# A change to a kernel

A Trainium2 kernel in raw Bass. Each change is traced through the code before it is run; then its result is given, and at the end why.

## The inputs

From the reference program:

~~~python
D_MODEL = 1024
BATCH = 1
SEQ = 128
DEPTH = 1
DEC_BATCH = 1
DEC_SEQ = 512
PAST_LEN = 128
GRID_W = 64
HEAD_DIM = 64
N_HEADS_A = D_MODEL // 2 // HEAD_DIM
N_KV_A = N_HEADS_A // 4
N_HEADS_B = D_MODEL // 2 // HEAD_DIM
N_KV_B = N_HEADS_B // 4
Q_A_W = N_HEADS_A * HEAD_DIM
KV_A_W = N_KV_A * HEAD_DIM
Q_B_W = N_HEADS_B * HEAD_DIM
KV_B_W = N_KV_B * HEAD_DIM
IN_W = Q_A_W + 2 * KV_A_W + Q_B_W + 2 * KV_B_W
MIX_W = Q_A_W + Q_B_W
BLOCK = 128
WINDOW = 128
ROPE_THETA = 10000.0
N_EXPERTS = 16
CAPACITY_FACTOR = 2
D_FF_EXPERT = D_MODEL
N_MOD = 6
EPS = 1e-6
NEG_INF = -1e30
kernel_name = 'hybrid_dit_prefix_gqa_swa_ec_moe_step'
_drawn_inputs = setup_inputs
def setup_inputs(seed: int = 0) -> dict:
    key = jax.random.key(seed)
    ks = jax.random.split(key, 24)
    f32 = jnp.float32
    def nrm(k, shape, scale=1.0):
        return jax.random.normal(k, shape, f32) * scale
    def gain(k, shape):
        return 1.0 + 0.05 * jax.random.normal(k, shape, f32)
    return {
        'x_prompt': nrm(ks[0], (BATCH, SEQ, D_MODEL)),
        'x_sample': nrm(ks[1], (DEC_BATCH, DEC_SEQ, D_MODEL)),
        'cache_a_k': nrm(ks[2], (DEC_BATCH, DEPTH, PAST_LEN, N_KV_A, HEAD_DIM)),
        'cache_a_v': nrm(ks[3], (DEC_BATCH, DEPTH, PAST_LEN, N_KV_A, HEAD_DIM)),
        'cache_b_k': nrm(ks[4], (DEC_BATCH, DEPTH, PAST_LEN, N_KV_B, HEAD_DIM)),
        'cache_b_v': nrm(ks[5], (DEC_BATCH, DEPTH, PAST_LEN, N_KV_B, HEAD_DIM)),
        'c': nrm(ks[6], (DEC_BATCH, D_MODEL)),
        'c_ctx': nrm(ks[7], (D_MODEL,)),
        'w_ada': nrm(ks[8], (DEPTH, D_MODEL, N_MOD * D_MODEL), 0.5 * D_MODEL ** -0.5),
        'b_ada': nrm(ks[9], (DEPTH, N_MOD * D_MODEL), 0.02),
        'g_pre_attn': gain(ks[10], (DEPTH, D_MODEL)),
        'w_in': nrm(ks[11], (DEPTH, D_MODEL, IN_W), D_MODEL ** -0.5),
        'g_qa': gain(ks[12], (DEPTH, HEAD_DIM)),
        'g_ka': gain(ks[13], (DEPTH, HEAD_DIM)),
        'sink_b': nrm(ks[14], (DEPTH, N_HEADS_B), 0.5),
        'w_out': nrm(ks[15], (DEPTH, MIX_W, D_MODEL), MIX_W ** -0.5),
        'g_post_attn': gain(ks[16], (DEPTH, D_MODEL)),
        'g_pre_ffn': gain(ks[17], (DEPTH, D_MODEL)),
        'w_router': nrm(ks[18], (DEPTH, D_MODEL, N_EXPERTS), D_MODEL ** -0.5),
        'w_gate': nrm(ks[19], (DEPTH, N_EXPERTS, D_MODEL, D_FF_EXPERT), D_MODEL ** -0.5),
        'w_up': nrm(ks[20], (DEPTH, N_EXPERTS, D_MODEL, D_FF_EXPERT), D_MODEL ** -0.5),
        'w_down': nrm(ks[21], (DEPTH, N_EXPERTS, D_FF_EXPERT, D_MODEL), D_FF_EXPERT ** -0.5),
        'g_post_ffn': gain(ks[22], (DEPTH, D_MODEL)),
    }
def setup_inputs(seed=0):
    import zlib
    import numpy as np
    out = dict(_drawn_inputs(seed))
    spreads = {}
    factors = {'g_qa': 3.173, 'sink_b': 8.0, 'g_post_ffn': 4.092}
    for name, (base, spread) in spreads.items():
        noise = np.random.default_rng([zlib.crc32(name.encode()), seed]).standard_normal(out[name].shape)
        drawn = base * np.exp(spread * noise) if base else spread * noise
        out[name] = jnp.asarray(drawn.astype(out[name].dtype))
    for name, factor in factors.items():
        out[name] = (out[name] * factor).astype(out[name].dtype)
    return out
~~~

## The kernel

This version passes the check below. Parts that the changes do not touch are left out, as marked.

~~~python
from contextlib import ExitStack
import numpy as np
import concourse.bass as bass
from concourse import mybir
F32 = mybir.dt.float32
I32 = mybir.dt.int32
U32 = mybir.dt.uint32
ALU = mybir.AluOpType
ACT = mybir.ActivationFunctionType
AX = mybir.AxisListType
P = 128
D = 1024
KC = D // P
CTX = 128
LAT = 512
TILES = (CTX + LAT) // P
LT = LAT // P
TOK = CTX + LAT
DH = 64
HEADS = 8
PAIRS = HEADS // 2
E = 16
CAP_L = 2 * LAT // E
# ... lines 24 to 26 left out
QUART = D // 4
N_MOD = 6
EPS = 1e-6
SLOTS = 6
UNIT = 4096
NEG = -1e30
CTX_ROWS = 4 * CTX + 4 * (CPAD - CAP_C)
UNITS = ([("ada", m, h) for m in (0, 1) for h in (0, 1)] + [("win", s, 0) for s in range(3)]
# ... lines 35 to 40 left out
HEAD_UNITS = ([(0, h, t) for t in range(TILES) for h in range(HEADS)]
# ... lines 42 to 48 left out
def key_parts(g, t):
    if t == 0:
        return [(0, TOK, CTX)]
    if g == 0:
        return [(0, 0, 512), (512, 512, TOK - 512)]
# ... lines 54 to 63 left out
def build(nc, A, out):
    ctx = ExitStack()
    with ctx:
        def sb(name, n, dt=F32):
            return ctx.enter_context(nc.sbuf_tensor(name, [P, n], dt))
        def sem(name):
            return ctx.enter_context(nc.semaphore(name))
        def dram(name, shape):
# ... lines 72 to 80 stand in the diff
        cache = sb("cache", 4 * P)
        ident = sb("ident", P)
        mod = sb("mod", N_MOD * QUART)
        gpost = sb("gpost", 2 * QUART)
        gpre = sb("gpre", 2 * KC)
        colmod = sb("colmod", 4 * 2 * KC)
        wr = sb("wr", KC * E)
        cvec = sb("cvec", 2 * KC)
        gqk = sb("gqk", 2 * DH)
        sink = sb("sink", HEADS)
        nsink = sb("nsink", HEADS)
        small = sb("small", 160)
# ... lines 93 to 104 stand in the diff
        sq = reg3[:, 1024:1536]
        rot = reg3[:, 1536:2560].rearrange("p (b n) -> p b n", b=2)
        rot2 = reg3[:, 2560:3072]
        rope = reg3[:, 3072:3584].rearrange("p (a t d) -> p a t d", a=2, t=LT)
        ropeq = reg3[:, 3584:4096].rearrange("p (a t d) -> p a t d", a=2, t=LT)
        silu = reg3[:, 4352:4608].rearrange("p (c m) -> p c m", c=KC)
        rot3 = reg3[:, 4608:5120]
# ... lines 112 to 121 stand in the diff
        sso, mso, rso = small[:, 15:20], small[:, 20:25], small[:, 25:30]
        ss2, ms2, rs2 = small[:, 30:35], small[:, 35:40], small[:, 40:45]
        ssh, msh, rsh = small[:, 45:53], small[:, 53:61], small[:, 61:69]
        mx, negm, den, rden, esink = (small[:, 69 + 2 * i:71 + 2 * i] for i in range(5))
        lmax, lsum, lrec = small[:, 80:85], small[:, 85:90], small[:, 90:95]
        ssf, msf, rsf = small[:, 95:100], small[:, 100:105], small[:, 105:110]
        logit = kt[:, 0:80].rearrange("p (t e) -> p t e", t=TILES)
        expl = kt[:, 80:160].rearrange("p (t e) -> p t e", t=TILES)
        aff = kt[0:E, 256:256 + TOK]
        vals_l, vals_c = kt[0:E, 1024:1024 + CAP_L], kt[0:E, 1088:1088 + CAP_C]
        idxu_l = kt[0:E, 1104:1104 + CAP_L].bitcast(U32)
        idxu_c = kt[0:E, 1168:1168 + CAP_C].bitcast(U32)
        idxf_l, idxf_c = kt[0:E, 1184:1184 + CAP_L], kt[0:E, 1248:1248 + CAP_C]
        lists = kt[0:E, 1280:1280 + 4 * P].rearrange("e (a r) -> e a r", a=4)
        row_l = kt[:, 1800:1800 + E + 1].bitcast(I32)
        row_c = kt[:, 1820:1820 + E + 1].bitcast(I32)
        g_l, g_c = kt[:, 1840:1840 + E], kt[:, 1856:1856 + E]
# ... lines 139 to 146 stand in the diff
        aT_c = reg1[:, 3584:3840].rearrange("p (j q s) -> p j q s", j=2, q=4)
        y_l, y_c = reg1[:, 3840:4352], reg1[:, 4352:4608]
        squares = x_in
        zeros = qt[:, 0:QUART]
        rows_l, rows_c = dram("rows_l", [2 * LAT, HALF]), dram("rows_c", [CTX_ROWS, QUART])
        sum_l, sum_c = dram("sum_l", [2 * LAT, HALF]), dram("sum_c", [CTX_ROWS, QUART])
        ps = ctx.enter_context(nc.psum_tensor("ps", [P, 8, 512], F32))
        flat = ps[:, :, :].rearrange("p b n -> p (b n)")
        out_lat, out_ctx = ps[:, 2:4, :], ps[:, 0:2, :]
        two = [flat[:, 0:1024], flat[:, 1024:2048], flat[:, 2048:3072]]
        def scores_at(u):
# ... lines 158 to 164 stand in the diff
        x_squared, x_mean, x_rstd, x_normed = sem("x_squared"), sem("x_mean"), sem("x_rstd"), sem("x_normed")
        ada_half, ada_done, mod_ready = sem("ada_half"), sem("ada_done"), sem("mod_ready")
        modcol_done, modcol_ready = sem("modcol_done"), sem("modcol_ready")
        xt_done, ht_ready, htc_ready = sem("xt_done"), sem("ht_ready"), sem("htc_ready")
        proj_done, nat_ready, sq_ready = sem("proj_done"), sem("nat_ready"), sem("sq_ready")
        head_mean, head_rstd, rot_ready = sem("head_mean"), sem("head_rstd"), sem("rot_ready")
        qk_turned, qkT_ready = sem("qk_turned"), sem("qkT_ready")
        scores_done, negmax_ready, exp_done = sem("scores_done"), sem("negmax_ready"), sem("exp_done")
# ... lines 173 to 176 left out
        x_again, masks_in = sem("x_again"), sem("masks_in")
# ... lines 178 to 180 left out
        xn_ready, xn_turned, h2_ready, router_done = (sem("xn_ready"), sem("xn_turned"), sem("h2_ready"),
                                                      sem("router_done"))
        rows_stored = sem("rows_stored")
# ... lines 184 to 189 left out
        xe_turned, xe_scaled, xe_ready = sem("xe_turned"), sem("xe_scaled"), sem("xe_ready")
        gate_a, gate_b, up_a, up_b, down_a, down_b = (sem(n) for n in (
            "gate_a", "gate_b", "up_a", "up_b", "down_a", "down_b"))
        up_c, silu_done = sem("up_c"), sem("silu_done")
        act_l_ready, act_l_turned = sem("act_l_ready"), sem("act_l_turned")
        act_c_ready, act_c_turned = sem("act_c_ready"), sem("act_c_turned")
        actT_l_ready, actT_c_ready, y_ready = sem("actT_l_ready"), sem("actT_c_ready"), sem("y_ready")
# ... lines 197 to 203 left out
        LOADS = [sum((2 if UNITS[v][:2] == ("win", 0) else 1) for v in range(len(UNITS)) if slot_of(v) == s)
                 for s in range(SLOTS)]
        block = ctx.enter_context(nc.Block())
        @block.sync
        def _(sp):
            sp.dma_start(cvec[:, :], A["c_columns"]).then_inc(cond_in, 16)
            freed = []
            n_half = n_ada = 0
            for kind, m, h in UNITS:
                if kind == "ada" and h == 0:
                    n_half += 1
                    freed.append((ada_half, n_half))
                elif kind == "ada":
                    n_ada += 1
                    freed.append((ada_done, n_ada))
                elif kind == "win":
# ... lines 220 to 222 left out
            for u, (kind, m, h) in enumerate(UNITS):
                dst = ring_slot(slot_of(u))
                before = unit_before(u, slot_of(u))
                if before is not None:
                    sp.wait_ge(*freed[before])
                if u == 2:
                    for t in range(TILES):
                        src = A["x_prompt"][0] if t == 0 else A["x_sample"][0, (t - 1) * P:t * P]
                        sp.dma_start(x_in[:, t, :], src).then_inc(x_loaded[t], 16)
                if kind == "ada":
                    src = A["w_ada"][0].rearrange("(p c) n -> p c n", c=KC)[:, 4 * h:4 * h + 4, m * D:(m + 1) * D]
                    sp.dma_start(dst.rearrange("p (c n) -> p c n", c=4), src).then_inc(slot_in[slot_of(u)], 16)
                elif kind == "win":
                    w = A["w_in"][0].rearrange("(c p) n -> p c n", p=P)
                    d = dst.rearrange("p (c n) -> p c n", c=KC)
                    if m == 0:
                        sp.dma_start(d[:, :, 0:256], w[:, :, 512:768]).then_inc(slot_in[slot_of(u)], 16)
                        sp.dma_start(d[:, :, 256:512], w[:, :, 1280:1536]).then_inc(slot_in[slot_of(u)], 16)
                    else:
                        first = 0 if m == 1 else 768
                        sp.dma_start(d, w[:, :, first:first + 512]).then_inc(slot_in[slot_of(u)], 16)
# ... lines 244 to 263 stand in the diff
                src = (sum_c[0:4 * CTX].rearrange("(p q) n -> p (q n)", q=4) if t == 0 else
                       sum_l[2 * (t - 1) * P:2 * t * P].rearrange("(p q) n -> p (q n)", q=2))
                sp.dma_start(total[:, t, :], src).then_inc(sum_in[t], 16)
        @block.tensor
        def _(pe):
            def landed(u):
                loads = sum((2 if UNITS[v][:2] == ("win", 0) else 1) for v in range(u + 1) if slot_of(v) == slot_of(u))
                pe.wait_ge(slot_in[slot_of(u)], 16 * loads)
            def unit_at(u, c):
                return ring_slot(slot_of(u)).rearrange("p (c n) -> p c n", c=c)
            ada_units = [u for u, x in enumerate(UNITS) if x[0] == "ada"]
            win_units = [u for u, x in enumerate(UNITS) if x[0] == "win"]
            wout_units = [u for u, x in enumerate(UNITS) if x[0] == "wout"]
            def ada(m):
                if m:
                    pe.wait_ge(mod_ready, m)
                for h in (0, 1):
# ... lines 281 to 283 left out
                    for c in range(4):
                        for q in range(4):
                            last = pe.matmul(ps[32 * q:32 * q + 32, 4, 0:QUART], silu[:, 4 * h + c, :],
                                             w[:, c, q * QUART:(q + 1) * QUART],
                                             start=(h == 0 and c == 0), stop=(h == 1 and c == 3))
                    last.then_inc(ada_done if h else ada_half, 1)
# ... lines 290 to 314 left out
            def project(i):
                s, t = divmod(i, TILES)
                if i == 1:
                    pe.wait_ge(ht_ready, KC)
# ... lines 319 to 323 left out
                for c in range(KC):
                    if i == 0:
                        if c + 2 < KC:
                            turn_x(c + 2)
                        pe.wait_ge(htc_ready, c + 1)
                    last = pe.matmul(ps[:, i % 2, :], hT[:, c, t * P:(t + 1) * P], w[:, c, :],
                                     start=(c == 0), stop=(c == KC - 1))
                last.then_inc(proj_done, 1)
            def turn_qk(k):
                if k >= 2:
                    pe.wait_ge(qkT_ready, k - 1)
# ... lines 335 to 338 left out
                else:
                    pe.wait_ge(rot_ready, k)
                    s, t = divmod(k - 1, TILES)
                    if s == 0:
                        for g in (0, 1):
                            src = kv_ctx[:, 256 * g:256 * g + P] if t == 0 else rot[:, (k - 1) % 2, g * P:(g + 1) * P]
                            last = pe.transpose(bank[:, g * P:(g + 1) * P], src, ident[:, :])
                    else:
                        for i in range(PAIRS):
# ... lines 348 to 363 left out
            def scores(u):
                g, h, t = HEAD_UNITS[u]
                if u == 0:
                    pe.wait_ge(qkT_ready, 3 * TILES + 1)
# ... lines 368 to 374 stand in the diff
                g, h, t = HEAD_UNITS[u]
                pe.wait_ge(probs_ready, u + 1)
                if u == 0:
                    pe.wait_ge(mod_ready, N_MOD)
# ... lines 379 to 383 left out
            def values(k):
                g, h, t = HEAD_UNITS[2 * k]
# ... lines 386 to 389 left out
                for n, b in enumerate(blocks):
# ... lines 391 to 402 left out
            n_units = len(HEAD_UNITS)
            def cast_gate(n, r):
                cond, half = divmod(r, 2)
# ... lines 406 to 424 left out
            def project_out(o, first, last_one):
                t = OUT_ORDER[o]
                dst = out_ctx if t == 0 else out_lat
                for i in range(first, last_one):
# ... lines 429 to 437 left out
                    if n == 0 and c >= 4:
                        pe.wait_ge(attn_ready, A_UNITS // 2 + PAIRS * o + c - 3)
# ... lines 440 to 444 left out
            def turn_x1(o, half):
# ... lines 446 to 458 left out
                last.then_inc(xn_turned, 1)
# ... lines 460 to 484 left out
            project_out(4, 0, KC)
# ... lines 486 to 488 left out
            project_out(4, KC, KC + 4)
            turn_x1(3, 1)
            project_out(4, KC + 4, 2 * KC)
            route_logits(3)
            pe.wait_ge(aff_ready, 1)
            for t in range(1, TILES):
                last = pe.transpose(ps[0:E, 2, (t - 1) * P:t * P], expl[:, t, :], ident[:, :])
# ... lines 496 to 502 left out
            pe.transpose(ps[0:E, 3, 0:P], expl[:, 0, :], ident[:, :]).then_inc(aff_turned, 1)
            pe.wait_ge(lists_ready, 1)
            for a in range(4):
                last = pe.transpose(ps[:, 7, a * E:(a + 1) * E], lists[:, a, :], ident[0:E, 0:E])
            last.then_inc(lists_turned, 1)
            G, U, GC, Y, YC, TX, TC, TA = (ps[:, b, :] for b in range(8))
            def turn_rows(n):
                pe.wait_ge(gathered_l, n * 16 + 16)
                pe.wait_ge(gathered_c, n * 16 + 16)
                for j in range(4):
                    pe.transpose(TX[:, j * P:(j + 1) * P], xg_l[:, j * P:(j + 1) * P], ident[:, :])
                for j in range(2):
                    last = pe.transpose(TC[:, j * P:(j + 1) * P], xg_c[:, j * P:(j + 1) * P], ident[:, :])
# ... lines 516 to 521 stand in the diff
                for j in range(4):
                    for n in (0, 1):
                        last = pe.matmul(o[64 * n:64 * n + 64, :], x[:, j, hf, :], w[:, j, n * HALF:(n + 1) * HALF],
                                         start=(hf == 0 and j == 0), stop=(hf == 1 and j == 3))
                return last
            def product_c(s, o, x):
                w = ring_slot(s).rearrange("p (c n) -> p c n", c=4)
                hf = s % 2
                for j in range(4):
                    c = 4 * hf + j
                    for q in range(4):
                        last = pe.matmul(o[32 * q:32 * q + 32, :], x[:, c % 2, c // 2, :],
                                         w[:, j, q * QUART:(q + 1) * QUART], start=(c == 0), stop=(c == KC - 1))
                return last
# ... lines 536 to 564 stand in the diff
                pe.wait_ge(actT_l_ready, e + 1)
                product_l(4, Y, aT_l).then_inc(down_a, 1)
# ... lines 567 to 572 stand in the diff
            def load(dst, src, **how):
                act.dma_start(dst, src, **how).then_inc(consts_in, 16)
                n_loads[0] += 1
            act.dma_start(ident[:, :], A["identity"]).then_inc(early_in, 16)
            act.dma_start(gpre[:, :], A["g_pre_columns"]).then_inc(early_in, 16)
            b_rows = A["b_ada"][0].rearrange("(m q n) -> q m n", m=N_MOD, q=4)
            for q in range(4):
                act.dma_start(modq[32 * q:32 * q + 32, :, :], b_rows[q:q + 1].to_broadcast([32, N_MOD, QUART]))\
                    .then_inc(early_in, 16)
            load(cache[:, 0:P], A["cache_a_k"][0, 0].rearrange("t h d -> t (h d)"))
            load(cache[:, P:2 * P], A["cache_a_v"][0, 0].rearrange("t h d -> t (h d)"))
            load(cache[:, 2 * P:3 * P], A["cache_b_k"][0, 0].rearrange("t h d -> t (h d)"))
            load(cache[:, 3 * P:4 * P], A["cache_b_v"][0, 0].rearrange("t h d -> t (h d)"))
            load(gqk[:, 0:DH], A["g_qa"].to_broadcast([P, DH]))
            load(gqk[:, DH:2 * DH], A["g_ka"].to_broadcast([P, DH]))
            load(rope[:, :, :, :].rearrange("p a t d -> p (a t) d"),
                 A["rope_tables"].rearrange("a (t p) d -> p (a t) d", p=P))
            load(sink[:, :], A["sink_b"].to_broadcast([P, HEADS]))
            load(wr[:, :].rearrange("p (c e) -> p c e", e=E), A["w_router"][0].rearrange("(c p) e -> p c e", p=P))
            for n, name in enumerate(("g_post_attn", "g_post_ffn")):
                rows = A[name].rearrange("a (q n) -> q a n", q=4)
                for q in range(4):
                    load(gpost[32 * q:32 * q + 32, n * QUART:(n + 1) * QUART], rows[q].to_broadcast([32, QUART]))
# ... lines 596 to 598 left out
            act.activation(silu[:, :, 0:2], cvec[:, :].rearrange("p (c k) -> p k c", c=2), ACT.Silu).then_inc(silu_ready, 1)
            for t in range(TILES):
                act.wait_ge(x_loaded[t], 16)
                act.activation(xn[:, t, :], x_in[:, t, :], ACT.Square, accum_out=ss1[:, t:t + 1]).then_inc(x_squared, 1)
# ... lines 603 to 606 left out
            for c in range(KC):
                act.wait_ge(xt_done, c + 1)
                act.activation(hT[:, c, 0:P], ps[:, 5 + c % 2, 0:P], ACT.Identity, bias=cmod[:, 0, 0, c:c + 1],
                               scale=cmod[:, 1, 0, c:c + 1]).then_inc(htc_ready, 1)
            for i in range(3 * TILES):
# ... lines 612 to 621 left out
                    if i:
                        act.wait_ge(head_mean, i)
                    act.activation(sq[:, 0:n], ps[:, i % 2, 0:n], ACT.Square).then_inc(sq_ready, 1)
                act.activation(dst, ps[:, i % 2, :], ACT.Copy).then_inc(nat_ready, 1)
# ... lines 626 to 637 stand in the diff
                n = key_count(g, t)
                b = u % 2
                act.wait_ge(negmax_ready, u + 1)
                if u >= 2:
# ... lines 642 to 644 left out
                act.activation(probs[:, b, 0:n], scores_at(u)[:, 0:n], ACT.Exp, bias=negm[:, b:b + 1],
                               scale=DH ** -0.5, accum_out=den[:, b:b + 1]).then_inc(exp_done, 1)
            def copy_gate(n, r):
                cond, half = divmod(r, 2)
                act.wait_ge(gate_cast, 4 * n + r + 1)
                bank = (4 + r % 2) if n else (2 + r % 2)
                act.activation(gate_rows[:, cond, half * HALF:(half + 1) * HALF], ps[:, bank, :],
                               ACT.Copy).then_inc(gate_ready, 1)
            def square_out(o):
                t = OUT_ORDER[o]
                act.wait_ge(wout_done, o + 1)
                act.activation(xn[:, t, :].rearrange("p (a n) -> p a n", a=2), out_lat if t else out_ctx, ACT.Square,
                               accum_out=sso[:, t:t + 1]).then_inc(o_squared, 1)
            def square_x1(o):
                t = OUT_ORDER[o]
                act.wait_ge(x1_ready, o + 1)
                act.activation(xn[:, t, :], xr[:, t, :], ACT.Square, accum_out=ss2[:, t:t + 1]).then_inc(x1_squared, 1)
            def normalise_x1(o):
                t = OUT_ORDER[o]
                act.wait_ge(x1_rstd, o + 1)
                act.activation(xn[:, t, :], xr[:, t, :], ACT.Identity, scale=rs2[:, t:t + 1]).then_inc(xn_ready, 1)
            def store_rows(o):
                t = OUT_ORDER[o]
                act.wait_ge(xn_ready, o + 1)
                if t == 0:
                    act.dma_start(rows_c[0:4 * CTX].rearrange("(p q) n -> p (q n)", q=4), xn[:, 0, :]).then_inc(rows_stored, 16)
                else:
                    act.dma_start(rows_l[2 * (t - 1) * P:2 * t * P].rearrange("(p q) n -> p (q n)", q=2),
                                  xn[:, t, :]).then_inc(rows_stored, 16)
            exponentials(0)
            for u in range(n_units):
                g, h, t = HEAD_UNITS[u]
# ... lines 677 to 686 left out
                act.activation(pT[:, k % 2, u % 2, 0:n], two[2][:, 0:n], ACT.Copy).then_inc(pT_ready, 1)
# ... lines 688 to 695 left out
            normalise_x1(4)
            store_rows(4)
            act.wait_ge(logits_ready, 2)
# ... lines 699 to 712 stand in the diff
                               accum_out=ssf[:, t:t + 1]).then_inc(f_squared, 1)
            for t in range(TILES):
                act.wait_ge(f_ready, t + 1)
# ... lines 716 to 719 left out
        def _(dve):
# ... lines 721 to 727 left out
            for t in range(TILES):
                dve.wait_ge(x_squared, t + 1)
                dve.tensor_scalar(ms1[:, t:t + 1], ss1[:, t:t + 1], 1.0 / D, EPS, ALU.mult, ALU.add).then_inc(x_mean, 1)
            dve.wait_ge(early_in, 16 * N_EARLY)
            cols = ps[:, 7, 0:2 * P].rearrange("p (j q r) -> p q j r", j=2, q=4)
            def columns(m):
                n = COLS[m]
                dve.wait_ge(modcol_done, n + 1)
                for cond in (0, 1):
# ... lines 737 to 739 left out
                    else:
                        g = gpre[:, (n // 2) * KC:(n // 2 + 1) * KC].rearrange("p (q j) -> p q j", j=2)
                        last = dve.scalar_tensor_tensor(dst, cols[:, :, :, cond], 1.0, g, ALU.add, ALU.mult)
                last.then_inc(modcol_ready, 1)
            dve.wait_ge(ada_done, 1)
            dve.tensor_tensor(modq[:, 0, :], ps[:, 4, 0:QUART], modq[:, 0, :], ALU.add).then_inc(mod_ready, 1)
            columns(0)
            dve.wait_ge(ada_done, 2)
            dve.tensor_tensor(modq[:, 1, :], ps[:, 4, 0:QUART], modq[:, 1, :], ALU.add).then_inc(mod_ready, 1)
            columns(1)
            dve.wait_ge(modcol_ready, 2)
            for c in range(KC):
                dve.wait_ge(xt_done, c + 1)
                dve.tensor_scalar(hT[:, c, P:TOK], ps[:, 2 + c % 2, :], cmod[:, 1, 1, c:c + 1], cmod[:, 0, 1, c:c + 1],
                                  ALU.mult, ALU.add).then_inc(ht_ready, 1)
            dve.wait_ge(consts_in, 16 * N_CONSTS)
            link(dve.tensor_scalar(nsink[:, :], sink[:, :], -1.0, None, ALU.mult))
            gq = gqk[:, 0:DH]
            gq_swap = gq.rearrange("p (a b d) -> p a b d", a=2, b=2)
            for t in range(LT):
                dve.tensor_tensor(ropeq[:, 0, t, :], rope[:, 0, t, :], gq, ALU.mult)
                for b in (0, 1):
                    last = dve.tensor_tensor(ropeq[:, 1, t, :].rearrange("p (a b d) -> p a b d", a=2, b=2)[:, :, b, :],
                                             rope[:, 1, t, :].rearrange("p (a b d) -> p a b d", a=2, b=2)[:, :, b, :],
                                             gq_swap[:, :, 1 - b, :], ALU.mult)
            link(last)
            def rotate(dst, src, heads, tables, t, order):
# ... lines 767 to 771 left out
                dve.tensor_tensor(direct, src.rearrange("p (h d) -> p h d", d=DH), cos, ALU.mult)
                for b in (0, 1):
                    sin = tables[:, 1, t, :].rearrange("p (a b d) -> p a b d", a=2, b=2)[:, :, b, :]
                    last = dve.tensor_tensor(rot3[:, 0:n].rearrange(by_pair, a=2, b=2, d=16)[:, :, :, b, :],
                                             src.rearrange(by_pair, a=2, b=2, d=16)[:, :, :, 1 - b, :],
                                             sin.unsqueeze(1).to_broadcast([P, heads, 2, 16]), ALU.mult)
                link(last)
                return dve.tensor_tensor(dst, order(direct), order(crossed), ALU.add)
# ... lines 780 to 783 left out
            def qk_out(k):
# ... lines 785 to 787 left out
                if k == 0 or s == 0:
                    at = 0 if k == 0 else (TOK if t == 0 else t * P)
# ... lines 790 to 792 left out
                    dve.tensor_copy(kT[0:64, :, 0, at:at + P], b3[0:64])
                    dve.tensor_copy(kT[64:128, :, 1, at:at + P], b3[64:128]).then_inc(qkT_ready, 1)
                else:
                    if k == TILES + 1:
# ... lines 797 to 803 stand in the diff
                if i - 1 in ADA_AFTER:
                    m = ADA_AFTER[i - 1]
                    dve.wait_ge(ada_done, m + 1)
                    dve.tensor_tensor(modq[:, m, :], ps[:, 4, 0:QUART], modq[:, m, :], ALU.add).then_inc(mod_ready, 1)
                if i - 3 in ADA_AFTER and ADA_AFTER[i - 3] in COLS:
                    columns(ADA_AFTER[i - 3])
                src = kv_ctx[:, :] if i == 0 else nat[:, i % 2, :]
                heads = 2 if s == 0 else HEADS
                if s < 2:
                    dve.wait_ge(sq_ready, i + 1)
                    link(dve.tensor_reduce(ssh[:, 0:heads], sq[:, 0:heads * DH].rearrange("p (h d) -> p h d", d=DH),
                                           AX.X, ALU.add))
                    dve.tensor_scalar(msh[:, 0:heads], ssh[:, 0:heads], 1.0 / DH, EPS, ALU.mult, ALU.add)\
# ... lines 817 to 820 left out
                n3 = src[:, 0:heads * DH].rearrange("p (h d) -> p h d", d=DH)
                if s < 2:
                    dve.wait_ge(head_rstd, i + 1)
                    link(dve.tensor_tensor(n3, n3, rsh[:, 0:heads].unsqueeze(2).to_broadcast([P, heads, DH]), ALU.mult))
                if s == 0:
                    gained = dve.tensor_tensor(n3, n3, gqk[:, DH:2 * DH].unsqueeze(1).to_broadcast([P, heads, DH]),
                                               ALU.mult)
# ... lines 828 to 835 left out
                if s == 0:
                    link(rotate(rot[:, i % 2, 0:P].rearrange("p (h d) -> p h d", d=DH), src[:, 0:P], 2, rope, t - 1, same))
                    link(dve.tensor_copy(vl[:, t - 1, 0:P], src[:, P:2 * P]))
                    link(rotate(rot[:, i % 2, P:2 * P].rearrange("p (h d) -> p h d", d=DH), src[:, 2 * P:3 * P], 2,
                                rope, t - 1, same))
                    dve.tensor_copy(vl[:, t - 1, P:2 * P], src[:, 3 * P:4 * P]).then_inc(rot_ready, 1)
                else:
                    dst = rot[:, i % 2, :].rearrange("p (j s d) -> p j s d", s=2, d=DH)
                    if t:
                        rotate(dst, src, HEADS, ropeq if s == 1 else rope, t - 1, paired).then_inc(rot_ready, 1)
                    elif s == 1:
                        dve.tensor_tensor(dst, paired(n3), gq.unsqueeze(1).unsqueeze(1).to_broadcast([P, 4, 2, DH]),
                                          ALU.mult).then_inc(rot_ready, 1)
# ... lines 849 to 852 left out
            dve.wait_ge(mod_ready, N_MOD)
            dve.tensor_tensor(modq[:, 2, :], modq[:, 2, :], gpost[:, 0:QUART], ALU.mult).then_inc(gate_gained, 1)
            dve.tensor_tensor(modq[:, 5, :], modq[:, 5, :], gpost[:, QUART:], ALU.mult).then_inc(gate_gained, 1)
            n_units = len(HEAD_UNITS)
            n_sink = [0]
            def maxima(u):
                g, h, t = HEAD_UNITS[u]
                n, b = key_count(g, t), u % 2
                dve.wait_ge(scores_done, u + 1)
                if g and u == A_UNITS:
                    dve.wait_ge(masks_in, 16)
                if g and t:
# ... lines 865 to 869 left out
                    else:
                        at, m = (P, 0) if before else (n - P, 1)
# ... lines 872 to 884 left out
            def out_mean(o):
                t = OUT_ORDER[o]
                dve.wait_ge(o_squared, o + 1)
                dve.tensor_scalar(mso[:, t:t + 1], sso[:, t:t + 1], 1.0 / D, EPS, ALU.mult, ALU.add).then_inc(o_mean, 1)
            def gate_out(o):
# ... lines 890 to 893 left out
                dve.scalar_tensor_tensor(xn[:, t, :].rearrange("p (a n) -> p a n", a=2), out_lat if t else out_ctx,
                                         rso[:, t:t + 1],
                                         gate_rows[:, min(t, 1), :].rearrange("p (a n) -> p a n", a=2),
                                         ALU.mult, ALU.mult).then_inc(o_scaled, 1)
            def add_out(o):
                t = OUT_ORDER[o]
                if o == 0:
                    dve.wait_ge(x_again, 16 * TILES)
                dve.wait_ge(o_scaled, o + 1)
                dve.tensor_tensor(xr[:, t, :], xr[:, t, :], xn[:, t, :], ALU.add).then_inc(x1_ready, 1)
            def x1_mean_of(o):
                t = OUT_ORDER[o]
                dve.wait_ge(x1_squared, o + 1)
                dve.tensor_scalar(ms2[:, t:t + 1], ss2[:, t:t + 1], 1.0 / D, EPS, ALU.mult, ALU.add).then_inc(x1_mean, 1)
            def modulate_x1(o, half):
                t = OUT_ORDER[o]
                cond, tt = min(t, 1), slice(t * P, (t + 1) * P)
                dve.wait_ge(xn_turned, 2 * o + half + 1)
# ... lines 912 to 915 left out
                dve.tensor_tensor(h2T[:, 4 * half:4 * half + 4, tt], v, shift, ALU.add).then_inc(h2_ready, 1)
# ... lines 917 to 951 left out
            def softmax(n, tiles, bank):
# ... lines 953 to 958 left out
                link(dve.tensor_reduce(lsum[:, tiles], expl[:, tiles, :], AX.X, ALU.add))
                link(dve.reciprocal(lrec[:, tiles], lsum[:, tiles]))
                dve.tensor_tensor(expl[:, tiles, :], expl[:, tiles, :], wide(lrec), ALU.mult).then_inc(aff_ready, 1)
# ... lines 962 to 970 left out
            link(dve.tensor_copy(aff[:, CTX:], ps[0:E, 2, :]))
# ... lines 972 to 980 left out
            link(dve.tensor_copy(aff[:, 0:CTX], ps[0:E, 3, 0:CTX]))
# ... lines 982 to 986 left out
            for h in (0, 1):
                o = h * CAP_L
                dve.tensor_scalar(lists[:, 0, o:o + CAP_L], idxf_l, 2.0, float(h), ALU.mult, ALU.add)
                dve.tensor_copy(lists[:, 1, o:o + CAP_L], vals_l)
            for q in range(4):
                o = q * CPAD
                dve.tensor_scalar(lists[:, 2, o:o + CAP_C], idxf_c, 4.0, float(q), ALU.mult, ALU.add)
                last = dve.tensor_copy(lists[:, 3, o:o + CAP_C], vals_c)
            last.then_inc(lists_ready, 1)
            dve.wait_ge(lists_turned, 1)
            turned = ps[:, 7, 0:4 * E].rearrange("p (a e) -> p a e", a=4)
            dve.tensor_copy(row_l[:, 0:E], turned[:, 0, :])
# ... lines 999 to 1005 stand in the diff
                by_l = [cmod[:, m, 1, :].rearrange("p (h j) -> p j h", h=2).unsqueeze(3).to_broadcast([P, 4, 2, CAP_L])
# ... lines 1007 to 1030 stand in the diff
                dve.tensor_tensor(total[:, t, :], total[:, t, :], gate_rows[:, min(t, 1), :], ALU.mult).then_inc(f_gated, 1)
            def last_sum(t):
                dve.wait_ge(f_rstd, t + 1)
                dve.wait_ge(f_gated, t + 1)
                dve.scalar_tensor_tensor(total[:, t, :], total[:, t, :], rsf[:, t:t + 1], xr[:, t, :],
                                         ALU.mult, ALU.add).then_inc(f_ready, 1)
# ... lines 1037 to 1042 left out
        def _(pool):
            pool.memset(zeros, 0.0).then_inc(zeros_set, 1)
            pool.memset(kt[:, :], 0.0).then_inc(kt_cleared, 1)
# ... lines 1046 to 1053 left out
            pool.dma_start(sum_l.rearrange("(p a) (b n) -> p (a b) n", p=P, n=QUART),
                           zeros.unsqueeze(1).to_broadcast([P, 16, QUART])).then_inc(added_l, 16)
            pool.dma_start(sum_c.rearrange("(p a) n -> p a n", p=64),
                           zeros[0:64].unsqueeze(1).to_broadcast([64, CTX_ROWS // 64, QUART])).then_inc(added_c, 16)
# ... lines 1058 to 1061 left out
            for o, t in enumerate(OUT_ORDER):
                root(rso[:, t:t + 1], mso[:, t:t + 1], 1, o_mean, o_rstd, o + 1)
                root(rs2[:, t:t + 1], ms2[:, t:t + 1], 1, x1_mean, x1_rstd, o + 1)
            pool.wait_ge(scores_done, len(HEAD_UNITS))
# ... lines 1066 to 1068 left out
            pool.memset(kt[:, 1800:1840].bitcast(I32), 0).then_inc(pad_set, 1)
            def hold(pool):
                pool.tensor_tensor(held, mhalf[:, 0:1], mhalf[:, 1:2], ALU.add).then_inc(held_ops, 1)
# ... lines 1072 to 1081 left out
            pool.wait_ge(rows_stored, 16 * TILES)
            pool.wait_ge(pad_cleared, 16)
            gather(0)
            with pool.Fori(0, E) as e:
# ... lines 1086 to 1092 left out
                pool.wait_ge(y_ready, e + 2)
                hold(pool)
                pool.indirect_dma_start(sum_l, bass.IndirectOffsetOnAxis(ap=put_l, axis=0), y_l, None,
                                        compute_op=ALU.add).then_inc(added_l, 16)
                pool.indirect_dma_start(sum_c, bass.IndirectOffsetOnAxis(ap=put_c, axis=0), y_c, None,
                                        compute_op=ALU.add).then_inc(added_c, 16)
            pool.wait_ge(added_l, 16 * (E + 1))
            pool.wait_ge(added_c, 16 * (E + 1))
# ... lines 1101 to 1108 left out
def shape_constants():
    half = DH // 4
# ... lines 1111 to 1120 left out
    masks = np.zeros((2, P, P), np.float32)
# ... lines 1122 to 1142 left out
~~~

## The check

Each version is built for the chip and then run in the instruction-level simulator with its race detector on. The run must end, and the outputs must be finite and agree with the reference within bounds. A version can fail by a data race, a semaphore race, a deadlock, NaN or inf, wrong values, a read of memory that it has not written, or a refusal by the build. The simulator fills memory that was never written with NaN and refuses most reads of bytes that still belong to an earlier tile.

## Change 1, to the kernel above

~~~diff
--- before.py
+++ after.py
@@ -72,9 +72,9 @@
             return nc.dram_tensor(name, shape, F32, kind="Internal").ap()
         ring = sb("ring", SLOTS * UNIT)
         reg1 = sb("reg1", KC * TOK)
-        reg2 = sb("reg2", KC * TOK)
+        reg2_qt = sb("reg2_qt", KC * TOK + 2 * PAIRS * TOK)
+        reg2, qt = reg2_qt[:, 0:KC * TOK], reg2_qt[:, KC * TOK:]
         reg3 = sb("reg3", KC * TOK)
-        qt = sb("qt", 2 * PAIRS * TOK)
         kt = sb("kt", 2 * 2 * (TOK + CTX))
         v_lat = sb("v_lat", LT * 256)
         kv_ctx = sb("kv_ctx", 512)
@@ -93,12 +93,14 @@
         mhalf = sb("mhalf", 16)
         held = small[:, 110:111]
         def ring_slot(s):
+            if s >= SLOTS:
+                return reg2_qt[:, (s - SLOTS) * UNIT:(s - SLOTS + 1) * UNIT]
             return ring[:, s * UNIT:(s + 1) * UNIT]
         x_in = reg1[:, :].rearrange("p (t d) -> p t d", t=TILES)
-        hT = reg2[:, :].rearrange("p (c n) -> p c n", c=KC)
+        hT = reg2.rearrange("p (c n) -> p c n", c=KC)
         attnT = reg1[:, :].rearrange("p (c n) -> p c n", c=KC)
         h2T = attnT
-        xn = reg2[:, :].rearrange("p (t d) -> p t d", t=TILES)
+        xn = reg2.rearrange("p (t d) -> p t d", t=TILES)
         xr = reg3[:, :].rearrange("p (t d) -> p t d", t=TILES)
         total = xn
         nat = reg3[:, 0:1024].rearrange("p (b n) -> p b n", b=2)
@@ -112,10 +114,10 @@
         probs = ring[:, 0:1280].rearrange("p (b n) -> p b n", b=2)
         pT = ring[:, 1280:3840].rearrange("p (b h n) -> p b h n", b=2, h=2)
         masks = ring[:, 3840:4096].rearrange("p (a j) -> p a j", a=2)
-        qT = qt[:, :].rearrange("p (g i n) -> p g i n", g=2, i=PAIRS)
+        qT = qt.rearrange("p (g i n) -> p g i n", g=2, i=PAIRS)
         kT = kt[:, :].rearrange("p (g v n) -> p g v n", g=2, v=2)
         vl = v_lat[:, :].rearrange("p (t n) -> p t n", t=LT)
-        gate_rows = qt[:, 0:2 * D].rearrange("p (c n) -> p c n", c=2)
+        gate_rows = qt[:, 3072:3072 + 2 * D].rearrange("p (c n) -> p c n", c=2)
         cmod = colmod[:, :].rearrange("p (m c k) -> p m c k", m=4, c=2)
         modq = mod[:, :].rearrange("p (m n) -> p m n", m=N_MOD)
         ss1, ms1, rs1 = small[:, 0:5], small[:, 5:10], small[:, 10:15]
@@ -139,8 +141,8 @@
         get_l, get_c = kt[:, 1872:1873].bitcast(I32), kt[:, 1873:1874].bitcast(I32)
         put_l, put_c = kt[:, 1874:1875].bitcast(I32), kt[:, 1875:1876].bitcast(I32)
         xg_l, xg_c = reg1[:, 0:512], reg1[:, 512:768]
-        xT_l = reg1[:, 768:1280].rearrange("p (j h s) -> p j h s", j=4, h=2)
-        xT_c = reg1[:, 1280:1536].rearrange("p (j q s) -> p j q s", j=2, q=4)
+        xT_l = [v.rearrange("p (j h s) -> p j h s", j=4, h=2) for v in (reg1[:, 768:1280], kt[:, 2048:2560])]
+        xT_c = [v.rearrange("p (j q s) -> p j q s", j=2, q=4) for v in (reg1[:, 1280:1536], kt[:, 2560:2816])]
         s_l, s_c = reg1[:, 1536:2048], reg1[:, 2048:2304]
         a_l, a_c = reg1[:, 2304:2816], reg1[:, 2816:3072]
         aT_l = reg1[:, 3072:3584].rearrange("p (j h s) -> p j h s", j=4, h=2)
@@ -158,7 +160,7 @@
             return two[u % 2] if u < A_UNITS else ps[:, u % 2, :]
         cond_in, early_in, consts_in = sem("cond_in"), sem("early_in"), sem("consts_in")
         x_loaded = [sem(f"x_loaded{t}") for t in range(TILES)]
-        slot_in = [sem(f"slot_in{s}") for s in range(SLOTS)]
+        slot_in = [sem(f"slot_in{s}") for s in range(SLOTS + 2)]
         zeros_set, pad_cleared = sem("zeros_set"), sem("pad_cleared")
         kt_cleared, mhalf_set = sem("kt_cleared"), sem("mhalf_set")
         silu_cleared, silu_ready = sem("silu_cleared"), sem("silu_ready")
@@ -244,20 +246,41 @@
                 else:
                     src = A["w_out"][0].rearrange("(c p) n -> p c n", p=P)[:, 4 * h:4 * h + 4, :]
                     sp.dma_start(dst.rearrange("p (c n) -> p c n", c=4), src).then_inc(slot_in[slot_of(u)], 16)
-            def expert_weight(e, s):
-                w = (A["w_gate"], A["w_up"], A["w_down"])[s // 2]
-                src = w[0].rearrange("e (c p) n -> e p c n", p=P)[e][:, 4 * (s % 2):4 * (s % 2) + 4, :]
+            sp.wait_ge(qkT_ready, 3 * TILES + 1)
+            sp.wait_ge(ada_done, N_MOD)
+            sp.dma_start(masks, A["window_masks"].rearrange("a p j -> p a j")).then_inc(masks_in, 16)
+            for t in range(TILES):
+                src = A["x_prompt"][0] if t == 0 else A["x_sample"][0, (t - 1) * P:t * P]
+                sp.dma_start(xr[:, t, :], src).then_inc(x_again, 16)
+            def expert_weight(e, kind, half, s):
+                w = (A["w_gate"], A["w_up"], A["w_down"])[kind]
+                src = w[0].rearrange("e (c p) n -> e p c n", p=P)[e][:, 4 * half:4 * half + 4, :]
                 sp.dma_start(ring_slot(s).rearrange("p (c n) -> p c n", c=4), src).then_inc(slot_in[s], 16)
             for s in (1, 2, 3, 0, 4, 5):
                 sp.wait_ge(*freed[unit_before(len(UNITS), s)])
                 if s == 0:
                     sp.wait_ge(pv_done, len(HEAD_UNITS) // 2)
-                expert_weight(0, s)
-            with sp.Fori(1, E) as e:
-                for s, used in enumerate((gate_a, gate_b, up_a, up_b, down_a, down_b)):
+                expert_weight(0, s // 2, s % 2, s)
+            sp.wait_ge(scores_done, len(HEAD_UNITS))
+            sp.wait_ge(rows_stored, 16 * TILES)
+            sp.wait_ge(xn_turned, 2 * TILES)
+            for half in (0, 1):
+                expert_weight(1, 0, half, SLOTS + half)
+            def expert_loads(e, odd, last=False):
+                for half, used in ((0, up_a), (1, up_b)):
                     sp.wait_ge(used, e)
-                    expert_weight(e, s)
-            sp.wait_ge(rows_stored, 16 * TILES)
+                    expert_weight(e, 1, half, 2 + half)
+                if not last:
+                    for half, used in ((0, gate_a), (1, gate_b)):
+                        sp.wait_ge(used, e)
+                        expert_weight(e + 1, 0, half, half if odd else SLOTS + half)
+                for half, used in ((0, down_a), (1, down_b)):
+                    sp.wait_ge(used, e)
+                    expert_weight(e, 2, half, 4 + half)
+            with sp.Fori(0, E // 2 - 1) as pair:
+                expert_loads(pair * 2 + 1, True)
+                expert_loads(pair * 2 + 2, False)
+            expert_loads(E - 1, True, last=True)
             sp.wait_ge(added_l, 16 * (E + 1))
             sp.wait_ge(added_c, 16 * (E + 1))
             for t in range(TILES):
@@ -368,7 +391,7 @@
                 if u >= 2:
                     pe.wait_ge(exp_done, u - 1)
                 for at, k0, n in key_parts(g, t):
-                    last = pe.matmul(scores_at(u)[:, at:at + n], qT[:, g, h % 4, t * P:(t + 1) * P],
+                    last = pe.matmul(scores_at(u)[:, at:at + n], qT[:, 1 - g, h % 4, t * P:(t + 1) * P],
                                      kT[:, g, h // 4, k0:k0 + n], start=True, stop=True)
                 last.then_inc(scores_done, 1)
             def turn_probs(u):
@@ -516,6 +539,11 @@
                 last.then_inc(xe_turned, 1)
             def weight_in(s, e):
                 pe.wait_ge(slot_in[s], e * 16 + 16 * (LOADS[s] + 1))
+            def gate_in(half, pair, odd):
+                if odd:
+                    pe.wait_ge(slot_in[SLOTS + half], pair * 16 + 16)
+                else:
+                    pe.wait_ge(slot_in[half], pair * 16 + 16 * (LOADS[half] + 1))
             def product_l(s, o, x):
                 w = ring_slot(s).rearrange("p (c n) -> p c n", c=4)
                 hf = s % 2
@@ -536,29 +564,35 @@
             pe.wait_ge(rows_ready, 1)
             pe.wait_ge(gate_ready, 8)
             turn_rows(0)
-            with pe.Fori(0, E) as e:
-                pe.wait_ge(xe_ready, e + 1)
-                for half, used in ((0, gate_a), (1, gate_b)):
-                    weight_in(half, e)
-                    product_c(half, GC[:, 0:QUART], xT_c)
-                    product_l(half, G, xT_l).then_inc(used, 1)
-                pe.wait_ge(y_ready, e + 1)
+            def gate_product(pair, odd, half):
+                gate_in(half, pair, odd)
+                s = SLOTS * odd + half
+                product_c(s, GC[:, 0:QUART], xT_c[odd])
+                product_l(s, G, xT_l[odd]).then_inc((gate_a, gate_b)[half], 1)
+            def expert(e, odd, following):
                 weight_in(2, e)
-                product_c(2, YC[:, QUART:], xT_c)
-                product_l(2, U, xT_l).then_inc(up_a, 1)
+                product_c(2, GC[:, QUART:], xT_c[odd])
+                product_l(2, U, xT_l[odd]).then_inc(up_a, 1)
+                turn_rows(e + 1)
                 weight_in(3, e)
-                product_c(3, YC[:, QUART:], xT_c).then_inc(up_c, 1)
-                product_l(3, U, xT_l).then_inc(up_b, 1)
-                turn_rows(e + 1)
+                product_c(3, GC[:, QUART:], xT_c[odd]).then_inc(up_c, 1)
+                product_l(3, U, xT_l[odd]).then_inc(up_b, 1)
+                pe.wait_ge(silu_done, e * 2 + 2)
                 pe.wait_ge(act_c_ready, e + 1)
+                if following:
+                    pe.wait_ge(xe_ready, e + 2)
+                    gate_product(*following, 0)
                 for j in range(2):
-                    last = pe.transpose(GC[:, QUART + j * P:QUART + (j + 1) * P], a_c[:, j * P:(j + 1) * P],
+                    last = pe.transpose(TC[:, QUART + j * P:QUART + (j + 1) * P], a_c[:, j * P:(j + 1) * P],
                                         ident[:, :])
                 last.then_inc(act_c_turned, 1)
                 pe.wait_ge(act_l_ready, e + 1)
                 for j in range(4):
                     last = pe.transpose(TA[:, j * P:(j + 1) * P], a_l[:, j * P:(j + 1) * P], ident[:, :])
                 last.then_inc(act_l_turned, 1)
+                if following:
+                    gate_product(*following, 1)
+                pe.wait_ge(y_ready, e + 1)
                 weight_in(4, e)
                 pe.wait_ge(actT_c_ready, e + 1)
                 product_c(4, YC[:, 0:QUART], aT_c)
@@ -567,6 +601,14 @@
                 weight_in(5, e)
                 product_c(5, YC[:, 0:QUART], aT_c)
                 product_l(5, Y, aT_l).then_inc(down_b, 1)
+            pe.wait_ge(xe_ready, 1)
+            gate_product(0, 0, 0)
+            gate_product(0, 0, 1)
+            with pe.Fori(0, E // 2 - 1) as pair:
+                expert(pair * 2, 0, (pair, 1))
+                expert(pair * 2 + 1, 1, (pair + 1, 0))
+            expert(E - 2, 0, (E // 2 - 1, 1))
+            expert(E - 1, 1, None)
         @block.scalar
         def _(act):
             n_loads = [0]
@@ -626,12 +668,6 @@
             act.wait_ge(rot_ready, 1)
             for n, first in enumerate((0, P, 2 * P, 3 * P)):
                 act.dma_start(out[2 + n][0, 0].rearrange("t h d -> t (h d)"), kv_ctx[:, first:first + P]).then_inc(stored, 16)
-            act.wait_ge(qkT_ready, 3 * TILES + 1)
-            act.wait_ge(ada_done, N_MOD)
-            act.dma_start(masks, A["window_masks"].rearrange("a p j -> p a j")).then_inc(masks_in, 16)
-            for t in range(TILES):
-                src = A["x_prompt"][0] if t == 0 else A["x_sample"][0, (t - 1) * P:t * P]
-                act.dma_start(xr[:, t, :], src).then_inc(x_again, 16)
             n_units = len(HEAD_UNITS)
             def exponentials(u):
                 g, h, t = HEAD_UNITS[u]
@@ -699,14 +735,20 @@
             act.activation(expl[:, 0, :], logit[:, 0, :], ACT.Exp).then_inc(logits_exp, 1)
             for r in range(4):
                 copy_gate(1, r)
-            with act.Fori(0, E) as e:
+            def silu_gate(e):
                 act.wait_ge(gate_b, e + 1)
                 act.activation(s_l, ps[:, 0, :], ACT.Silu).then_inc(silu_done, 1)
                 act.activation(s_c, ps[:, 2, 0:QUART], ACT.Silu).then_inc(silu_done, 1)
+            def copy_turned(e):
                 act.wait_ge(act_c_turned, e + 1)
-                act.activation(aT_c.rearrange("p j q s -> p (j q s)"), ps[:, 2, QUART:], ACT.Copy).then_inc(actT_c_ready, 1)
+                act.activation(aT_c.rearrange("p j q s -> p (j q s)"), ps[:, 6, QUART:], ACT.Copy).then_inc(actT_c_ready, 1)
                 act.wait_ge(act_l_turned, e + 1)
                 act.activation(aT_l.rearrange("p j h s -> p (j h s)"), ps[:, 7, :], ACT.Copy).then_inc(actT_l_ready, 1)
+            silu_gate(0)
+            with act.Fori(0, E - 1) as e:
+                copy_turned(e)
+                silu_gate(e + 1)
+            copy_turned(E - 1)
             for t in range(TILES):
                 act.wait_ge(sum_in[t], 16)
                 act.activation(squares[:, t, :], total[:, t, :], ACT.Square,
@@ -797,7 +839,7 @@
                         dve.wait_ge(added_l, 16)
                         dve.wait_ge(added_c, 16)
                         dve.wait_ge(pad_cleared, 16)
-                    dve.tensor_copy(qT[:, s - 1, :, t * P:(t + 1) * P],
+                    dve.tensor_copy(qT[:, 2 - s, :, t * P:(t + 1) * P],
                                     bank.rearrange("p (i n) -> p i n", i=PAIRS)).then_inc(qkT_ready, 1)
             for i in range(3 * TILES):
                 s, t = divmod(i, TILES)
@@ -999,7 +1041,7 @@
             dve.tensor_copy(g_l, turned[:, 1, :]).then_inc(y_ready, 1)
             dve.tensor_copy(row_c[:, 0:E], turned[:, 2, :])
             dve.tensor_copy(g_c, turned[:, 3, :]).then_inc(rows_ready, 1)
-            def modulate(n):
+            def modulate(n, odd):
                 dve.wait_ge(xe_turned, n + 1)
                 tx = ps[:, 5, :].rearrange("p (j h s) -> p j h s", j=4, h=2)
                 tc = ps[:, 6, 0:QUART].rearrange("p (j q s) -> p j q s", j=2, q=4)
@@ -1007,24 +1049,29 @@
                         for m in (2, 3)]
                 by_c = [cmod[:, m, 0, :].rearrange("p (q j) -> p j q", q=4).unsqueeze(3).to_broadcast([P, 2, 4, CPAD])
                         for m in (2, 3)]
-                dve.tensor_tensor(xT_l, tx, by_l[1], ALU.mult)
-                dve.tensor_tensor(xT_c, tc, by_c[1], ALU.mult).then_inc(xe_scaled, 1)
+                dve.tensor_tensor(xT_l[odd], tx, by_l[1], ALU.mult)
+                dve.tensor_tensor(xT_c[odd], tc, by_c[1], ALU.mult).then_inc(xe_scaled, 1)
                 dve.wait_ge(xe_scaled, n + 1)
-                dve.tensor_tensor(xT_l, xT_l, by_l[0], ALU.add)
-                dve.tensor_tensor(xT_c, xT_c, by_c[0], ALU.add).then_inc(xe_ready, 1)
-            modulate(0)
-            with dve.Fori(0, E) as e:
+                dve.tensor_tensor(xT_l[odd], xT_l[odd], by_l[0], ALU.add)
+                dve.tensor_tensor(xT_c[odd], xT_c[odd], by_c[0], ALU.add).then_inc(xe_ready, 1)
+            def activations(e):
                 dve.wait_ge(up_c, e + 1)
                 dve.wait_ge(silu_done, e * 2 + 2)
-                dve.tensor_tensor(a_c, s_c, ps[:, 4, QUART:], ALU.mult).then_inc(act_c_ready, 1)
+                dve.tensor_tensor(a_c, s_c, ps[:, 2, QUART:], ALU.mult).then_inc(act_c_ready, 1)
                 dve.wait_ge(up_b, e + 1)
                 dve.tensor_tensor(a_l, s_l, ps[:, 1, :], ALU.mult).then_inc(act_l_ready, 1)
-                modulate(e + 1)
+            def weigh(e):
                 dve.wait_ge(down_b, e + 1)
                 dve.wait_ge(added_l, e * 16 + 16)
                 dve.wait_ge(added_c, e * 16 + 16)
                 dve.tensor_scalar(y_l, ps[:, 3, :], g_l[:, bass.ds(e, 1)], None, ALU.mult)
                 dve.tensor_scalar(y_c, ps[:, 4, 0:QUART], g_c[:, bass.ds(e, 1)], None, ALU.mult).then_inc(y_ready, 1)
+            modulate(0, 0)
+            with dve.Fori(0, E // 2) as pair:
+                for odd in (0, 1):
+                    modulate(pair * 2 + odd + 1, 1 - odd)
+                    activations(pair * 2 + odd)
+                    weigh(pair * 2 + odd)
             def last_gated(t):
                 dve.wait_ge(f_squared, t + 1)
                 dve.tensor_scalar(msf[:, t:t + 1], ssf[:, t:t + 1], 1.0 / D, EPS, ALU.mult, ALU.add).then_inc(f_mean, 1)
~~~

### Trace

1. Hunks in order.
 (a) `reg2` and `qt` become views of one tensor `reg2_qt` of 5120 + 5120 columns.
 (b) `ring_slot(6)` and `ring_slot(7)` are columns 0:4096 and 4096:8192 of it.
 (c) `gate_rows` moves to `qt` 3072:5120.
 (d) `xT_l` and `xT_c` become pairs, the second in `kt` 2048:2816.
 (e) `slot_in` gets eight semaphores.
 (f) The mask and second x loads move from ACT to SP. SP gets paired expert loads, with gate weights in slots 0, 1 and 6, 7.
 (g) `qT` halves swap (`1 - g` on read, `2 - s` on write).
 (h) PE gets `gate_in`, `gate_product` and `expert`. The context up product moves from bank 4 to `GC[:, QUART:]` (bank 2), and the a_c transposes move from bank 2 to `TC[:, QUART:]` (bank 6).
 (i) ACT is split into `silu_gate` and `copy_turned`.
 (j) DVE runs `modulate(e+1)`, `activations(e)`, `weigh(e)`, unrolled by two.

2. Space and overlap. `reg2_qt` is the sum of the two old tensors, so SBUF does not grow. Slot 7 ends at column 8192, which is `qt` column 3072, exactly where `gate_rows` begins. `kt` has 2*2*768 = 3072 columns, so 2048:2816 fits and clears the row lists, which end at 1876. Closed.

3. Does `gate_rows` overwrite live queries? Old: columns 0:2048 lay inside `qT[:, 0]` (0:2560), holding g = 0. New: 3072:5120 lies inside `qT[:, 1]` (2560:5120), which `qT[:, 2 - s, ...]` fills for s = 1 and `qT[:, 1 - g, ...]` reads for g = 0. It again covers only g = 0 queries, so the ordering carries over. `zeros` is `qt` 0:256; the waits on `added_l`, `added_c` and `pad_cleared` sit at k = TILES + 1, before any `qT` write, so both halves are covered.

4. The moved x load overwrites `reg3`, home of `nat`, `sq`, `rot`, `rope` and `silu`. SP waits `qkT_ready` 16: the last copy follows PE's transposes of `rot`, which follow DVE's reads of what ACT wrote. `ada_done` 6 covers PE's reads of `silu`. Could SP stall before this point on attention? The units loaded before it replace "ada" or "win" units, as far as printed, and neither kind needs the masks. No cycle is visible.

5. Slots 6 and 7 first write: SP waits `scores_done` for all units (queries read), `rows_stored` 80 (row stores finished reading `xn`) and `xn_turned` 10 (PE finished reading `xn`). `total` lands there only after `added_l` reaches 16*17, which depends on the last `y_ready`, after PE's last products. Closed.

6. Weight counts. Expert 0's gate uses slot 0 at 16*(LOADS + 1). Expert 1's uses slot 6 at 16. For e = 1, SP waits `up_a` 1, loads up 1; `gate_a` 1, loads gate 2 into slot 0; `down_a` 1, loads down 1. PE asks for gate 2 with pair = 1: 16 + 16*(LOADS + 1), the second expert load. For e = 14, SP waits `gate_a` 14 and loads gate 15 into slot 6; that is its eighth load, 128, and PE waits 7*16 + 16 = 128. The last call loads up and down only. Every reload follows PE's release of the slot. Balanced.

7. Deadlock? PE expert(0): up half 0, `turn_rows(1)`, up half 1, `silu_done` 2, `act_c_ready` 1, `xe_ready` 2. DVE: `modulate(1)` waits `xe_turned` 2, then `activations(0)` waits `up_c` 1 and `silu_done` 2, then `weigh(0)` waits `down_b` 1. ACT: silu at `gate_b` 1, then the copies. All are produced earlier than needed. Expert 15 has no following gate, and still turns gather 16, as before. PE waits `y_ready` e + 1 before Y and YC: value 1 comes from the `g_l` copy. No cycle appears.

8. `xT[odd]` reuse: `modulate(e+2)` needs `turn_rows(e+2)` from expert e + 1, after expert e's up products on PE. Safe. `s_l` reuse: `silu_gate(e+1)` follows the wait `act_l_turned` e + 1, after DVE's product. Safe.

9. Bank 6: could the a_c transposes meet `modulate(e+1)` reading `tc`? DVE runs that modulate before the operation that raises `act_c_ready` e + 1, and PE waits for that count. ACT's copy of bank 6 is finished by `actT_c_ready` before PE starts the next expert. Closed, including expert 15.

10. Bank 2, accumulation bits. The gate's start clears the bank when the up group of the previous expert is complete; up's start comes when the gate group is complete. The Trainium skill's PSUM page says only bits are cleared, so the finished gate sums stay. Values are safe.

11. Bank 2, engines. Old context up went to bank 4 after `y_ready`. New: `gate_product(0, 0, 1)` ends with `product_l(s, G, xT_l[odd]).then_inc((gate_a, gate_b)[half], 1)`. ACT waits `gate_b` 1, runs Silu on bank 0, then `act.activation(s_c, ps[:, 2, 0:QUART], ACT.Silu)`. Meanwhile PE enters `expert(0, ...)`: `weight_in(2, e)`, then `product_c(2, GC[:, QUART:], xT_c[odd])`, writing bank 2. Does anything make PE wait for the Silu? `weight_in(2, 0)` concerns only a DMA. `pe.wait_ge(silu_done, e * 2 + 2)` stands after both up halves, too late for them.

12. Are the bytes disjoint? Yes, columns 0:256 against 256:512. But `o[32 * q:32 * q + 32, :]` for q = 0..3 covers all four quadrants, and ACT reads all 128 partitions. The Trainium skill's PSUM page says a TensorE write and a ScalarE read of one bank and quadrant collide even at disjoint columns, with an error and wrong reads. Timing: ACT's first Silu over 512 elements takes about 0.6 us, and the second about 0.4 us. PE issues 16 matmuls of 256 columns into bank 2, 4096 columns in all; even at one column per 2.4 GHz cycle that is about 1.7 us from the same moment. The weights of slot 2 were requested much earlier, before slots 6 and 7, so the two overlap.

13. Middle trip, e = 7: gate half 1 of expert 7 is issued in expert 6, then PE waits `y_ready` 7, `actT_c_ready` 7 and `actT_l_ready` 7. ACT raises that last count before `silu_gate(7)`, so it does not order the Silu either. Down products give it time but no order. Last trip, e = 15, is the same.

14. Other bank-2 pairs close: DVE's `ps[:, 2, QUART:]` read waits `silu_done`, and the next gate write waits `silu_done` and `act_c_ready`. Bank 0's next gate write also follows `silu_done`.

15. Weighing: buffers, counts and progress hold. The fault is PE's up write into bank 2 with no order against ACT's Silu read of that bank, met in expert 0 and repeated on every trip. The remaining doubt is whether the detector judges PSUM by bank or by bytes; by bytes nothing would be flagged. The forecast is a PSUM bank conflict at the first expert.

Verdict before the run: it fails with a data race (chance of passing: 21 in 100).

### Result

The version failed with a data race.

~~~text
PsumBankConflict: PSUM bank conflict (core 0): Activation READ(ps) and the earlier PE WRITE(ps) both use PSUM bank 2, partitions 0-31, and nothing orders them: the earlier instruction is PE instruction #1380 and engine Activation is only synchronized with PE instructions through #1371.
Prior Instruction I-2069 :  PE Matmult out=[dt.float32@ps_set+1280:[[4096, 32], [1, 256]]] in=[dt.float32@ring_set+10240:[[24576, 128], [1, 256]], dt.float32@reg1_set+1312:[[5120, 128], [1, 32]]] start_tensor_calc=False stop_tensor_calc=False tile_size=(128, 32) tile_position=(0, 0) 
Current Instruction I-3443 : ACT Activation out=[dt.float32@reg1_set+2048:[[5120, 128], [1, 256]]] in=[dt.float32@ps_set+1024:[[4096, 128], [1, 256]], 0, 1, 0] func=ActivationFunctionType.Silu  update:S[silu_done]++1
~~~

## Trying a fix

Steps 11 and 12 found it: PE #1380 writes `ps_set+1280`, bank 2 column 256; ACT's I-3443 reads from `ps_set+1024`, column 0, ordered only through PE #1371. The repair must put `silu_done` before `product_c(2, ...)`; bank 1's product can precede that wait.

~~~diff
--- before.py
+++ after.py
@@ -572,11 +572,11 @@
             def expert(e, odd, following):
                 weight_in(2, e)
-                product_c(2, GC[:, QUART:], xT_c[odd])
-                product_l(2, U, xT_l[odd]).then_inc(up_a, 1)
+                product_l(2, U, xT_l[odd])
+                pe.wait_ge(silu_done, e * 2 + 2)
+                product_c(2, GC[:, QUART:], xT_c[odd]).then_inc(up_a, 1)
                 turn_rows(e + 1)
                 weight_in(3, e)
                 product_c(3, GC[:, QUART:], xT_c[odd]).then_inc(up_c, 1)
                 product_l(3, U, xT_l[odd]).then_inc(up_b, 1)
-                pe.wait_ge(silu_done, e * 2 + 2)
                 pe.wait_ge(act_c_ready, e + 1)
                 if following:
~~~

Both Silu reads now finish before any up write enters bank 2, on every trip. ACT needs only `gate_b` e + 1 and the previous expert's transposes, all issued earlier by PE, so no cycle forms. `up_a` moves to the last reader of slot 2, keeping its count and release meaning. The moved wait still precedes the next gate write. The remaining risk is a later fault in the paired loops that the first stop hid; the printed banks and counts close, so a pass is likely. Chance of passing: 88 in 100.

The patched version passed the check.

The run confirms that the patched order passes the simulator's check; the patched version was not run on a chip. The patch cures the fault: PE cannot start the context up product in bank 2 before both Silus of that expert are done. It gives up the overlap of that product, `turn_rows(e + 1)` and both half-1 up products with the Silus, while `product_l(2, U, xT_l[odd])` stays ahead of the wait. The printed lines show no other place to mend.

## Why change 1 failed

The rule is the PSUM page's, as step 12 gives it: a TensorE write and a ScalarE read are kept apart by bank and quadrant, so disjoint columns need an order too. Before change 1 the context up product went to bank 4, which kept it out of the Silu's bank.

A run on a chip can be harmed: the page measured such pairs as an error with wrong reads. Whether they overlap on a chip was not run.

The trace in hindsight. Step 11 decided it, with step 12 supplying the bank-and-quadrant rule. The message settles step 15's doubt: disjoint bytes are still flagged.

Step 12 does not establish "even at one column per 2.4 GHz cycle that is about 1.7 us" as a floor. The four `q` outputs start at partitions 0, 32, 64 and 96, column tiles that the Trainium skill's TensorE page says can run concurrently. Step 12's sum leaves that concurrency out, so "so the two overlap" does not follow from it; only the missing order is proven.

Step 3's "the ordering carries over" and step 4's "as far as printed" rested on left-out lines. The patched version keeps those lines of change 1 unaltered and passes, though no run tested them alone.

To carry over. When a change moves a matmul output into the free columns of a PSUM bank that another engine still reads, check that a semaphore orders that read and every write that shares a 32-partition quadrant of the bank with it, since disjoint columns do not separate them.
